# A change to a kernel

A Trainium2 kernel in raw Bass. Each change is traced through the code before it is run; then its result is given, and at the end why.

## The inputs

From the reference program:

~~~python
D_MODEL = 1024
BATCH = 1
SEQ = 256
DEPTH = 2
N_A = DEPTH // 2
N_B = DEPTH - N_A
H_A = 16
NOPE_A = 64
ROPE_A = 32
V_A = 64
Q_LORA = 768
KV_LORA = 256
WIDTH_A = H_A * V_A
QBLOCK = 128
H_B = 16
HD_B = 64
WIDTH_B = H_B * HD_B
MOBA_BLOCK = 256
MOBA_TOPK = 3
QCHUNK = 8
THETA = 10000.0
LN_EPS = 1e-5
RMS_EPS = 1e-6
ALPHA = (2 * DEPTH) ** 0.25
BETA = (8 * DEPTH) ** (-0.25)
DEPTH_2 = 1
EPS = 1e-6
GRID_W = 64
D_MIX = D_MODEL
GLA_HEADS = 4
GLA_DK = 64
GLA_DV = 128
GLA_KEY_WIDTH = GLA_HEADS * GLA_DK
GLA_WIDTH = GLA_HEADS * GLA_DV
GLA_GATE_RANK = 16
GLA_GATE_NORM = 16.0
GLA_CHUNK = 64
ATT_HEADS = 8
ATT_KV_HEADS = 2
ATT_HEAD_DIM = 64
ATT_WIDTH = ATT_HEADS * ATT_HEAD_DIM
ATT_KV_WIDTH = ATT_KV_HEADS * ATT_HEAD_DIM
Q_BLOCK = 128
ROPE_THETA = 10000.0
N_GROUPS = 8
EXPERTS_PER_GROUP = 8
N_EXPERTS = N_GROUPS * EXPERTS_PER_GROUP
TOP_K = 2
D_EXPERT = 512
MOE_BLOCK = 128
D_IN = 2336
_drawn_inputs = setup_inputs
def setup_inputs(seed=0):
    out = dict(first_inputs(seed))
    for name, value in second_inputs(seed + 1).items():
        if name != "x":
            out[name + "_2"] = value
    return out
def setup_inputs(seed=0):
    import zlib
    import numpy as np
    out = dict(_drawn_inputs(seed))
    spreads = {}
    factors = {'mla_q_norm': 8.0,
     'mla_kv_norm': 8.0,
     'gla_up_fwd_bias_2': 3.324,
     'gla_up_bwd_bias_2': 2.951,
     'gla_out_gain_2': 6.815,
     'q_norm_gain_2': 3.028,
     'k_norm_gain_2': 4.171,
     'att_out_gain_2': 3.177,
     'norm2_gain_2': 2.891,
     'b_group_2': 6.954,
     'b_expert_2': 8.0,
     'final_gain_2': 2.834}
    for name, (base, spread) in spreads.items():
        noise = np.random.default_rng([zlib.crc32(name.encode()), seed]).standard_normal(out[name].shape)
        drawn = base * np.exp(spread * noise) if base else spread * noise
        out[name] = __import__('jax').numpy.asarray(drawn.astype(out[name].dtype))
    for name, factor in factors.items():
        out[name] = (out[name] * factor).astype(out[name].dtype)
    return out
~~~

## The kernel

This version passes the check below. Parts that the changes do not touch are left out, as marked.

~~~python
from contextlib import ExitStack
import numpy as np
import concourse.bass as bass
from concourse import mybir
ALU = mybir.AluOpType
ACT = mybir.ActivationFunctionType
AX = mybir.AxisListType
F32 = mybir.dt.float32
F32R = mybir.dt.float32r
BF16 = mybir.dt.bfloat16
I32 = mybir.dt.int32
P = 128
D = 1024
SEQ = 256
TILES = SEQ // P
KD = D // P
# ... lines 17 to 25 left out
RMS_EPS = 1e-6
GH, GDK, GDV = 4, 64, 128
GW = GH * GDK
CHUNK = 64
NCHUNK = SEQ // CHUNK
QH, KVH = 8, 2
NG, EPG = 8, 8
NE = NG * EPG
FE = 512
SLOTS = 32
GROUP = 4
ROUNDS = NE // GROUP
PASSES = SEQ // SLOTS
BIG = 1e30
RING = 6
SLOT = 4096
LAG = 2
BLOCKS = (
# ... lines 44 to 65 left out
def block_of(job):
    name, b, _ = job
    first = min(i for i, x in enumerate(BLOCKS) if x[0] == name)
    return first if name == "mla_w_ukv" else first + b
LAST_JOB = [max(n for n, job in enumerate(JOBS) if block_of(job) == b) for b in range(len(BLOCKS))]
SPLIT = [n for n, block in enumerate(BLOCKS) if block[0] in ("mla_w_in", "moba_w_kv", "moba_w_in", "moba_w_o")]
OUT_B = next(b for b in SPLIT if BLOCKS[b][0] == "moba_w_o")
PAIR = {b: (b % 2 if BLOCKS[b][0] == "mla_w_in" else int(BLOCKS[b][0] == "moba_w_o" and BLOCKS[b][2] > 0))
# ... lines 74 to 85 left out
def shape_constants():
# ... lines 87 to 104 left out
    src, dst = i[:, None], i[None, :]
# ... lines 106 to 108 left out
    out = {
# ... lines 110 to 118 left out
        "iota": np.tile(np.arange(SLOTS), (P, 1)),
# ... lines 120 to 123 left out
    at, out = 0, {}
# ... lines 125 to 128 left out
def build(nc, t):
    where, const_cols = const_layout()
    with ExitStack() as ctx:
        def sb(name, shape, dt=F32):
            return ctx.enter_context(nc.sbuf_tensor(name, shape, dt))
        def sem(name):
            return ctx.enter_context(nc.semaphore(name))
        bank = [ctx.enter_context(nc.psum_tensor(f"bank{i}", [P, 512], F32)) for i in range(8)]
# ... lines 137 to 146 left out
        ring = sb("ring", [P, RING, SLOT])
        ring_lo = shared("ring_lo", [P, RING, SLOT], ring_at)
        consts = sb("consts", [P, const_cols])
        res = sb("res", [P, TILES, D])
# ... lines 151 to 156 left out
        wide = sb("wide", [P, TILES, D])
# ... lines 158 to 160 left out
        early_down = nc.alloc_sbuf_tensor_at("early_down", [P, SLOT], F32, offset=val_at)
# ... lines 162 to 167 left out
        tmp = sb("tmp", [P, 2, 1024])
        small = sb("small", [P, 512])
# ... lines 170 to 179 left out
        rank = sb("rank", [P, TILES, NE])
        gates = sb("gates", [P, TILES, NE])
        largest = sb("largest", [P, 1], I32)
        def const(name):
            a, n = where[name]
            return consts[:, a:a + n]
        ident = const("ident")
# ... lines 187 to 211 left out
        masked = wide[:, :, 512:1024]
        norm2_row, final_row = gate[:, 0, :], gate[:, 1, :]
        extra = qk.rearrange("p (m n) -> p m n", m=2)
        picked = expert_area[:, 0:1024].rearrange("p (c s) -> p c s", c=KD)
        onehot = expert_area[:, 1024:1280].rearrange("p (t s) -> p t s", t=2)
        weighted = expert_area[:, 1280:1536].rearrange("p (t s) -> p t s", t=2)
        back = expert_area[:, 1536:1792]
        act_g = expert_area[:, 1792:1920]
        hidden = expert_area[:, 1920:2048]
        hidden_t = expert_area[:, 2048:2176]
        expert_out = expert_area[:, 2176:3200]
        top_diff = small[:, 172:174]
        g_exp = small[:, 200:216]
# ... lines 225 to 230 stand in the diff
        ident_landed = sem("ident_landed")
        consts_landed = sem("consts_landed")
        gains_landed = sem("gains_landed")
        ln_landed = sem("ln_landed")
        row_landed = sem("row_landed")
        small_landed = sem("small_landed")
        up_zeroed = sem("up_zeroed")
# ... lines 238 to 264 left out
        res_ready = sem("res_ready")
# ... lines 266 to 288 left out
        routing_ready = sem("routing_ready")
        gate_up_landed = [sem(f"gate_up_landed{i}") for i in range(2)]
        down_landed = [sem(f"down_landed{i}") for i in range(2)]
        onehot_ready = sem("onehot_ready")
        picked_in_psum = sem("picked_in_psum")
        picked_ready = sem("picked_ready")
        back_in_psum = sem("back_in_psum")
        back_ready = sem("back_ready")
        hidden_in_psum = sem("hidden_in_psum")
        silu_done = sem("silu_done")
        hidden_ready = sem("hidden_ready")
        hidden_t_in_psum = sem("hidden_t_in_psum")
        hidden_t_ready = sem("hidden_t_ready")
# ... lines 302 to 307 stand in the diff
        dve_chain = sem("dve_chain")
        out_ready = sem("out_ready")
        out_stored = sem("out_stored")
        block = ctx.enter_context(nc.Block())
        TR = {}
        count = 0
        for name, n in (("x", 4), ("gains", 1), ("latents", 4), ("q_a", 8), ("k_a", 8), ("att_a", 32), ("o_a", 4),
# ... lines 315 to 344 left out
        def _(sp):
            sp.dma_start(consts[:, 0:P], t["consts"][:, 0:P]).then_inc(ident_landed, 16)
            x_rows = t["x"].rearrange("b (t p) d -> p (b t) d", p=P)
            w_rows = t["mla_w_in"][0][:, 0:512].rearrange("(c p) n -> p c n", p=P)
            for i in range(4):
                if i < 2:
                    half = slice(512 * i, 512 * i + 512)
                    sp.dma_start(res[:, :, half], x_rows[:, :, half]).then_inc(x_landed[i], 16)
                sp.dma_start(quarter_of(i)[0].rearrange("p (c n) -> p c n", c=2),
                             w_rows[:, 2 * i:2 * i + 2, :]).then_inc(quarter_signal(i), 16)
            def load_small():
                rows = ((GAIN_Q, t["mla_q_norm"], 6), (6, t["mla_kv_norm"], 2), (GAIN_N1, t["norm1_gain_2"], 8),
# ... lines 357 to 359 left out
                for a, src, n in rows:
                    sp.dma_start(gain_rows[a:a + n, :], src[0].rearrange("(r p) -> r p", p=P)).then_inc(gains_landed, 16)
                for dst, src in ((router_b[:, 0:NG], t["b_group_2"]), (router_b[:, NG:], t["b_expert_2"]),
                                 (head_gain[:, 0:HD], t["q_norm_gain_2"]), (head_gain[:, HD:], t["k_norm_gain_2"])):
                    sp.dma_start(dst, src.to_broadcast([P, src.shape[1]])).then_inc(small_landed, 16)
            for b, (name, kc, first, n) in enumerate(BLOCKS):
# ... lines 366 to 368 left out
                if b >= RING:
                    sp.wait_ge(proj_in_psum, LAST_JOB[b - RING] + 1)
# ... lines 371 to 373 left out
                sp.dma_start(dst, src).then_inc(block_landed[slot], 16)
                if b == 2:
                    load_small()
                    sp.dma_start(consts[:, P:], t["consts"][:, P:]).then_inc(consts_landed, 16)
            def load_expert(e, parity, gate_up_free, down_free, dst=None, down_dst=None):
                dst = ring[:, 3 - 3 * parity:5 - 3 * parity, :] if dst is None else dst
                gate_up_free()
                for k, name in enumerate(("w_gate_2", "w_up_2")):
                    src = t[name][0, bass.ds(e, 1)].rearrange("e (p c) f -> p (e c f)", c=KD)
                    sp.dma_start(dst[:, k, :], src).then_inc(gate_up_landed[parity], 16)
                down_free()
                src = t["w_down_2"][0, bass.ds(e, 1)].rearrange("e (a p k) n -> p (e a) (k n)", a=2, k=2)
                down_dst = ring[:, 2 + 3 * parity, :] if down_dst is None else down_dst
                sp.dma_start(down_dst.rearrange("p (a n) -> p a n", a=2), src).then_inc(down_landed[parity], 16)
            def front_done(*slots):
                last = max(b for b in range(len(BLOCKS)) if b % RING in slots)
                return lambda: sp.wait_ge(proj_in_psum, LAST_JOB[last] + 1)
            def hidden_taken(count):
                return lambda: sp.wait_ge(hidden_in_psum, count)
            def down_taken(count):
                return lambda: sp.wait_ge(down_in_psum, count)
            def heads_used():
                sp.wait_ge(scores_in_psum, UNIT0["g"] + UNITS_G)
# ... lines 397 to 424 stand in the diff
                pool.wait_ge(rsqrt_done, n + 1)
                for tile in range(TILES):
                    o = wide[:, tile, 0:512]
                    o3 = o.rearrange("p (h d) -> p h d", h=4)
                    nc.gpsimd.tensor_tensor(o3, o3, r[:, 4 * tile:4 * tile + 4].rearrange(
                        "p (h a) -> p h a", a=1).to_broadcast([P, 4, GDV]), ALU.mult).then_inc(gla_normed, 1)
                    pool.wait_ge(gla_normed, tile + 1)
                    nc.gpsimd.tensor_tensor(o, o, gate[:, tile, 0:512], ALU.mult).then_inc(gla_gated, 1)
            def gate_outputs(kind):
                for n in range(4):
                    group, tile = n // TILES, n % TILES
                    half = slice(512 * group, 512 * group + 512)
                    pool.wait_ge(out_drained, OUT0[kind] + n + 1)
                    nc.gpsimd.tensor_tensor(wide[:, tile, half], wide[:, tile, half], gate[:, tile, half],
# ... lines 439 to 450 left out
        def _(act):
            def split_first(i):
                w, _, hi = quarter_of(i)
                act.wait_ge(quarter_signal(i), 16)
                nc.scalar.copy(hi, w).then_inc(hi_ready, 1)
# ... lines 456 to 465 left out
            def load_row(dst, src, signal):
                act.dma_start(dst, src.rearrange("(a n) -> a n", a=1).to_broadcast([P, src.shape[0]])).then_inc(
# ... lines 468 to 474 left out
            def squares(src, column, spare=tmp[:, 0, :]):
                return nc.scalar.activation(spare[:, 0:src.shape[-1]], src, ACT.Square,
                                            accum_out=small[:, column:column + 1])
            chain = [0]
            def link(ins):
                chain[0] += 1
                ins.then_inc(act_chain, 1)
                act.wait_ge(act_chain, chain[0])
            def split_hi(b, piece):
# ... lines 484 to 486 left out
                before = [x for x in SPLIT if x < b and PAIR[x] == PAIR[b]]
                if before and piece == 0:
                    act.wait_ge(hi_used, SPLIT.index(before[-1]) + 1)
                elif before:
                    act.wait_ge(proj_in_psum, LAST_JOB[before[-1]] + 1)
                nc.scalar.copy(hi, w).then_inc(hi_ready, 1)
# ... lines 493 to 498 left out
            for (_, _, tile), src in drained([("mla_w_in", 0, tile) for tile in range(TILES)]):
                link(squares(src[:, 0:512], 3 * tile))
                nc.scalar.copy(wide[:, tile, 0:512], src[:]).then_inc(proj_in_sbuf, 1)
            for (_, _, tile), src in drained([("mla_w_in", 1, tile) for tile in range(TILES)]):
# ... lines 503 to 505 left out
                nc.scalar.copy(wide[:, tile, 512:1024], src[:]).then_inc(proj_in_sbuf, 1)
            for (_, _, tile), src in drained([("mla_w_in", 2, tile) for tile in range(TILES)]):
                nc.scalar.copy(z_in[:, tile, :], src[:, 0:ROPE])
                nc.scalar.activation(gate[:, tile, 0:384], src[:, 32:416], ACT.Silu).then_inc(proj_in_sbuf, 1)
            for (_, b, tile), src in drained([("mla_w_in", b, tile) for b in (3, 4) for tile in range(TILES)]):
                a = 384 + 320 * (b - 3)
                nc.scalar.activation(gate[:, tile, a:a + 320], src[:, 0:320], ACT.Silu).then_inc(proj_in_sbuf, 1)
# ... lines 513 to 543 left out
            def softmax_units(kind, units):
                for u in range(units):
# ... lines 546 to 552 left out
                    nc.scalar.activation(probs[:, u % 4, 0:keys], score_bank[u % 4][:, 0:keys], ACT.Exp,
                                         bias=neg_max[:, n:n + 1], accum_out=row_sum[:, n:n + 1]).then_inc(
# ... lines 555 to 557 left out
            def drain_output(name, after=lambda tile: None):
                for tile in range(TILES):
                    for b in range(2):
                        src = start_job((name, b, tile))
                        nc.scalar.copy(wide[:, tile, 512 * b:512 * b + 512], src[:]).then_inc(proj_in_sbuf, 1)
                    after(tile)
            def stream_squares(n, tile, spare=tmp[:, 0, :]):
                act.wait_ge(res_ready, n + tile + 1)
                squares(res[:, tile, :], 16 + n + tile, spare).then_inc(sumsq_done, 1)
                act.wait_ge(sumsq_done, n + tile + 1)
# ... lines 568 to 575 left out
            for (_, b, tile), src in drained([("moba_w_kv", b, tile) for b in (2, 3) for tile in range(TILES)]):
                nc.scalar.copy(val[:, tile, 512 * (b - 2):512 * (b - 1)], src[:]).then_inc(proj_in_sbuf, 1)
            drain_heads("moba_w_in", SCALE_B, TR["k_b"] + 4)
            for (_, b, tile), src in drained([("moba_w_in", b, tile) for b in (2, 3) for tile in range(TILES)]):
                nc.scalar.activation(gate[:, tile, 512 * (b - 2):512 * (b - 1)], src[:], ACT.Silu).then_inc(
# ... lines 581 to 590 left out
            drain_output("moba_w_o", lambda tile: stream_squares(2, tile, gate[:, tile, :]))
            for tile in range(TILES):
                src = start_job(("w_in_2", 0, tile))
                nc.scalar.copy(z_in[:, tile, :], src[:, 0:32])
                nc.scalar.copy(att_q[:, tile, 0:384], src[:, 32:416]).then_inc(proj_in_sbuf, 1)
                src = start_job(("w_in_2", 1, tile))
                nc.scalar.copy(att_q[:, tile, 384:512], src[:, 0:128])
                nc.scalar.copy(att_kv[:, tile, :], src[:, 128:384]).then_inc(proj_in_sbuf, 1)
            for tile in range(TILES):
# ... lines 600 to 603 left out
                nc.scalar.activation(log, log, ACT.Ln, bias=const("ones")[:, 0:1]).then_inc(decay_log, 1)
            for tile in range(TILES):
                src = start_job(("w_in_2", 2, tile))
                nc.scalar.mul(gla_qk[:, tile, 0:GW], src[:, 0:GW], GDK ** -0.5)
                nc.scalar.copy(gla_qk[:, tile, GW:512], src[:, GW:512]).then_inc(proj_in_sbuf, 1)
            for tile in range(TILES):
# ... lines 610 to 620 left out
                nc.scalar.copy(val[:, tile, 0:512], src[:]).then_inc(proj_in_sbuf, 1)
            for tile in range(TILES):
                src = start_job(("w_in_2", 4, tile))
                nc.scalar.activation(gate[:, tile, 0:512], src[:], ACT.Silu).then_inc(proj_in_sbuf, 1)
            for tile in range(TILES):
                act.wait_ge(gla_intra, tile + 1)
                nc.scalar.copy(wide[:, tile, 0:512], proj_bank[tile][:]).then_inc(gla_copied, 1)
# ... lines 628 to 631 left out
            load_row(final_row, t["final_gain_2"], row_landed)
            for src, a, n in ((t["w_group_2"], 0, NG), (t["w_expert_2"], NG, NE)):
                act.dma_start(router_w[:, :, a:a + n], src[0].rearrange("(p c) n -> p c n", c=KD)).then_inc(
                    row_landed, 16)
            drain_output("w_out_2", lambda tile: stream_squares(4, tile))
            act.wait_ge(logits_in_psum, 1)
            nc.scalar.copy(small[:, 0:144], proj_bank[0][:, 0:144]).then_inc(proj_in_sbuf, 1)
            act.wait_ge(mask_ready, 1)
# ... lines 640 to 666 stand in the diff
            def link(ins):
                chain[0] += 1
                ins.then_inc(dve_chain, 1)
                dve.wait_ge(dve_chain, chain[0])
            def rsqrt(name):
                n, a, w = RSQRT[name]
                dve.wait_ge(rsqrt_done, n + 1)
                return rstd[:, a:a + w]
            def ask(name, ins):
                ins.then_inc(rsqrt_asked, 1)
            def variances(name):
                n, a, w = RSQRT[name]
                return var[:, a:a + w]
            tr = [0]
            def drain(dst, gain=None, rows=P, width=512):
                n = tr[0]
                dve.wait_ge(tr_in_psum, n + 1)
                src = tr_bank[n % 2][0:rows, 0:width]
# ... lines 685 to 687 left out
                else:
                    blocks = width // P
                    ins = nc.vector.tensor_tensor(dst, src, gain.rearrange("p (c a) -> p c a", a=1).to_broadcast(
# ... lines 691 to 731 left out
            nc.vector.tensor_copy(causal_b[:], const("causal")).then_inc(masks_cast, 1)
# ... lines 733 to 840 left out
            def rms_of_stream(name, first_ready, tile):
                rs, column = f"{name}t{tile}", 16 + first_ready + tile
                dve.wait_ge(sumsq_done, first_ready + tile + 1)
                ask(rs, nc.vector.tensor_scalar(variances(rs), small[:, column:column + 1], 1 / D, RMS_EPS,
                                                ALU.mult, ALU.add))
                return rsqrt(rs)
            def post_norm(layer, name):
                stats = small[:, 128:140].rearrange("p (c s) -> p c s", c=2)
# ... lines 849 to 1024 left out
            for tile in range(TILES):
# ... lines 1026 to 1029 left out
                last.then_inc(res_ready, 1)
# ... lines 1031 to 1072 left out
            first_max(e2, NE, top2, e_is, e_work, best2, hot2)
            nc.vector.tensor_tensor(top_diff, top2, top1, ALU.subtract).then_inc(mask_ready, 1)
            mask = view(768, NE)
            nc.vector.tensor_tensor(mask, hot1, hot2, ALU.add).then_inc(mask_ready, 1)
            dve.wait_ge(gates_exp, 2)
            g_sum = small[:, 180:182]
            link(nc.vector.tensor_reduce(g_sum, g_exp.rearrange("p (t n) -> p t n", t=TILES), AX.X, ALU.add))
            link(nc.vector.tensor_scalar(scal[:, 14:16], ratio, 1.0, None, ALU.add))
# ... lines 1081 to 1083 left out
            nc.vector.tensor_tensor(hot1, hot1, over(scal[:, 16:18], NE), ALU.mult)
            link(nc.vector.tensor_tensor(hot2, hot2, over(scal[:, 18:20], NE), ALU.mult))
            link(nc.vector.tensor_tensor(gates[:], hot1, hot2, ALU.add))
            dve.wait_ge(ranks_in_psum, 1)
            dve.wait_ge(mask_ready, 3)
            link(nc.vector.tensor_tensor(rank[:], proj_bank[1][:, 0:2 * NE].rearrange("p (t n) -> p t n", t=TILES),
                                         mask, ALU.mult))
# ... lines 1091 to 1147 stand in the diff
            def transposes(blocks):
                n = tr[0]
                if n >= 2:
                    pe.wait_ge(tr_in_sbuf, n - 1)
                for i, x in enumerate(blocks):
                    rows, cols = x.shape[0], x.shape[-1]
                    last = nc.tensor.transpose(tr_bank[n % 2][0:cols, P * i:P * i + rows], x, ident[0:rows, 0:rows])
# ... lines 1155 to 1159 left out
            def project(job, between=()):
# ... lines 1161 to 1164 left out
                w = ring[:, b % RING, 0:kc * width].rearrange("p (c n) -> p c n", c=kc)
# ... lines 1166 to 1173 left out
                first = 6 if name == "mla_w_ukv" else 0
# ... lines 1175 to 1381 left out
            def chunk_sums(n):
                way, step = KV_ORDER[n]
                chunk = step if way == 0 else NCHUNK - 1 - step
                tile, rows = chunk // 2, slice(CHUNK * (chunk % 2), CHUNK * (chunk % 2) + CHUNK)
# ... lines 1386 to 1395 left out
            def chunk_scores(j):
                tile, way, odd = j // 4, j // 2 % 2, j % 2
                at = slice(tile * P, tile * P + P)
                rows = slice(GDK * odd, GDK * odd + GDK)
# ... lines 1400 to 1412 left out
            for tile in range(TILES):
# ... lines 1414 to 1418 left out
                for h in range(GH):
                    pair, odd = h // 2, h % 2
                    rows = slice(GDK * odd, GDK * odd + GDK)
# ... lines 1422 to 1457 left out
            for tile in range(TILES):
                pe.wait_ge(routed_ready, tile + 1)
                for half in range(2):
                    transpose_rows(wide, tile, half)
                xt_ready()
                for c in range(KD):
                    last = nc.tensor.matmul(proj_bank[0][:, 72 * tile:72 * tile + 72], xt[:, c, tile * P:tile * P + P],
                                            router_w[:, c, :], start=(c == 0), stop=(c == KD - 1))
            last.then_inc(logits_in_psum, 1)
            pe.wait_ge(mask_ready, 3)
            mask = tmp[:, 0, 768:768 + 2 * NE]
            for n, (first, second) in enumerate((("tri", None), ("ones", "tri"), ("ones", "ones"))):
                dst = proj_bank[1][:, NE * n:NE * n + NE]
                last = nc.tensor.matmul(dst, const(first), mask[:, 0:NE], start=True, stop=second is None)
# ... lines 1472 to 1478 stand in the diff
                        last = nc.tensor.matmul(bank[c // 4][:, P * (c % 4):P * (c % 4) + P],
                                                routed[:, tile, c, :], onehot[:, tile, :], start=(tile == 0),
                                                stop=(tile == TILES - 1))
                    if c % 4 == 3:
                        last.then_inc(picked_in_psum, 1)
                pe.wait_ge(onehot_ready, 3 * n + 3)
# ... lines 1485 to 1538 stand in the diff
    nc = bacc.Bacc("TRN2", target_bir_lowering=False, num_devices=1,
                   dynamic_dma_scratch_size=1024)
    arrays = {name: np.ascontiguousarray(a) for name, a in inputs.items()}
    arrays["consts"] = np.concatenate(list(shape_constants().values()), axis=1)
    t = {name: nc.dram_tensor(f"in_{name}", a.shape, F32, kind="ExternalInput").ap() for name, a in arrays.items()}
    t["out"] = nc.dram_tensor("out_0", inputs["x"].shape, F32, kind="ExternalOutput").ap()
    build(nc, t)
    r = run(nc, [{f"in_{name}": a for name, a in arrays.items()}], core_ids=[0])
    return r.results[0]["out_0"]
~~~

## The check

Each version is built for the chip and then run in the instruction-level simulator with its race detector on. The run must end, and the outputs must be finite and agree with the reference within bounds. A version can fail by a data race, a semaphore race, a deadlock, NaN or inf, wrong values, a read of memory that it has not written, or a refusal by the build. The simulator fills memory that was never written with NaN and refuses most reads of bytes that still belong to an earlier tile.

## Change 1, to the kernel above

~~~diff
--- before.py
+++ after.py
@@ -225,6 +225,10 @@
         ratio = small[:, 216:218]
         g_diff = tmp[:, 0, 48:64]
         routed = wide.rearrange("p t (c k) -> p t c k", c=KD)
+        last_weighted = tmp[:, 0, 0:2 * P].rearrange("p (t s) -> p t s", t=TILES)
+        last_back = tmp[:, 0, 2 * P:4 * P]
+        last_out = onehot.rearrange("p t s -> p (t s)")
+        final_sum = [[bank[0], bank[1]], [bank[5], bank[6]]]
         x_landed = [sem(f"x_landed{i}") for i in range(2)]
         x_hi_drained = sem("x_hi_drained")
         quarter_landed = [sem(f"quarter_landed{i}") for i in range(3)]
@@ -302,6 +306,13 @@
         down_in_psum = sem("down_in_psum")
         down_drained_act = sem("down_drained_act")
         down_drained_dve = sem("down_drained_dve")
+        last_landed = [sem(f"last_landed{i}") for i in range(4)]
+        last_weighted_ready = sem("last_weighted_ready")
+        last_back_in_psum = sem("last_back_in_psum")
+        last_back_ready = sem("last_back_ready")
+        final_in_psum = sem("final_in_psum")
+        final_kept = sem("final_kept")
+        final_squared = sem("final_squared")
         sum_in_psum = sem("sum_in_psum")
         sum_added = sem("sum_added")
         act_chain = sem("act_chain")
@@ -397,28 +408,48 @@
             def front_used_and_landed():
                 front_done(3, 4)()
                 sp.wait_ge(gate_up_landed[0], 32)
-            def load_further_experts(before):
-                with sp.Fori(0, ROUNDS - 1) as r:
+            def load_further_experts(before, rounds):
+                with sp.Fori(0, rounds) as r:
                     for i in range(GROUP):
                         taken = before + GROUP * r + (GROUP - 1 + i)
                         load_expert(GROUP * r + (GROUP + i), i % 2, hidden_taken(taken), down_taken(taken))
+            def load_last_expert():
+                e = NE - 1
+                gate_up = ring[:, 0:2, :].rearrange("p m (c f) -> p m c f", c=KD)
+                hidden_taken(e - 1)()
+                src = t["w_gate_2"][0, e].rearrange("(p c) f -> p c f", c=KD)
+                sp.dma_start(gate_up[:, 0], src).then_inc(last_landed[0], 16)
+                src = t["w_up_2"][0, e].rearrange("(p c) f -> p c f", c=KD)
+                for half in range(2):
+                    at = slice(4 * half, 4 * half + 4)
+                    sp.dma_start(gate_up[:, 1, at], src[:, at]).then_inc(last_landed[half], 16)
+                down_taken(e - 1)()
+                src = t["w_down_2"][0, e].rearrange("(a p k) n -> a p (k n)", a=2, k=2)
+                for half in range(2):
+                    sp.dma_start(ring[:, 5, 2048 * half:2048 * half + 2048], src[half]).then_inc(
+                        last_landed[2 + half], 16)
             load_expert(0, 0, front_done(0, 1), front_done(2), ring[:, 0:2, :])
             load_expert(1, 1, heads_used, front_done(5), extra)
             load_expert(2, 0, front_used_and_landed, lambda: sp.wait_ge(down_landed[0], 16), None, early_down[:])
             sp.wait_ge(gate_up_landed[1], 32)
             load_expert(3, 1, hidden_taken(1), down_taken(2))
-            load_further_experts(0)
+            load_further_experts(0, ROUNDS - 2)
+            for i in range(GROUP - 1):
+                e = NE - GROUP + i
+                load_expert(e, i % 2, hidden_taken(e - 1), down_taken(e - 1))
+            load_last_expert()
             sp.wait_ge(routing_ready, 1)
             most = sp.value_load(largest[0:1, 0:1], min_val=0, max_val=SEQ)
             with sp.If(most > SLOTS):
                 with sp.Fori(1, PASSES) as p:
                     for e in range(GROUP):
                         load_expert(e, e % 2, hidden_taken(NE * p + (e - 1)), down_taken(NE * p + (e - 1)))
-                    load_further_experts(NE * p)
-            for tile in range(TILES):
-                sp.wait_ge(out_ready, tile + 1)
-                sp.dma_start(t["out"][0, tile * P:(tile + 1) * P, :], wide[:, tile, :]).then_inc(out_stored, 16)
-            sp.wait_ge(out_stored, 16 * TILES)
+                    load_further_experts(NE * p, ROUNDS - 1)
+            for n in range(4):
+                tile, half = n // 2, slice(512 * (n % 2), 512 * (n % 2) + 512)
+                sp.wait_ge(out_ready, n + 1)
+                sp.dma_start(t["out"][0, tile * P:(tile + 1) * P, half], wide[:, tile, half]).then_inc(out_stored, 16)
+            sp.wait_ge(out_stored, 16 * 4)
         @block.gpsimd
         def _(pool):
             def scale_gla_heads(r, n):
@@ -640,27 +671,44 @@
             nc.scalar.activation(g_exp, g_diff, ACT.Exp).then_inc(gates_exp, 1)
             act.wait_ge(mask_ready, 2)
             nc.scalar.activation(ratio, top_diff, ACT.Exp).then_inc(gates_exp, 1)
+            def take_picked(n):
+                for half in range(2):
+                    act.wait_ge(picked_in_psum, 2 * n + (half + 1))
+                    nc.scalar.copy(picked[:, 4 * half:4 * half + 4, :],
+                                   bank[half][:].rearrange("p (c s) -> p c s", c=4)).then_inc(picked_ready, 1)
+            def silu_gate(n, i):
+                act.wait_ge(hidden_in_psum, GROUP * n + (i + 1))
+                nc.scalar.activation(act_g, bank[2][:, 0:P], ACT.Silu).then_inc(silu_done, 1)
+            def drain_down(n, i):
+                act.wait_ge(down_in_psum, GROUP * n + (i + 1))
+                nc.scalar.copy(expert_out[SLOTS * i:SLOTS * i + SLOTS, 0:256], bank[4][0:32, 0:256])
+                nc.scalar.copy(expert_out[SLOTS * i:SLOTS * i + SLOTS, 256:512],
+                               bank[4][32:64, 0:256]).then_inc(down_drained_act, 1)
             def expert_rounds(rounds, base):
                 with act.Fori(0, rounds) as r:
-                    for half in range(2):
-                        act.wait_ge(picked_in_psum, 2 * (base + r) + (half + 1))
-                        nc.scalar.copy(picked[:, 4 * half:4 * half + 4, :],
-                                       bank[half][:].rearrange("p (c s) -> p c s", c=4)).then_inc(picked_ready, 1)
+                    take_picked(base + r)
                     for i in range(GROUP):
-                        act.wait_ge(hidden_in_psum, GROUP * (base + r) + (i + 1))
-                        nc.scalar.activation(act_g, bank[2][:, 0:P], ACT.Silu).then_inc(silu_done, 1)
-                        act.wait_ge(down_in_psum, GROUP * (base + r) + (i + 1))
-                        nc.scalar.copy(expert_out[SLOTS * i:SLOTS * i + SLOTS, 0:256], bank[4][0:32, 0:256])
-                        nc.scalar.copy(expert_out[SLOTS * i:SLOTS * i + SLOTS, 256:512],
-                                       bank[4][32:64, 0:256]).then_inc(down_drained_act, 1)
-            expert_rounds(ROUNDS, 0)
+                        silu_gate(base + r, i)
+                        drain_down(base + r, i)
             act.wait_ge(routing_ready, 1)
             most = act.value_load(largest[0:1, 0:1], min_val=0, max_val=SEQ)
+            expert_rounds(ROUNDS - 1, 0)
+            take_picked(ROUNDS - 1)
+            for i in range(GROUP - 1):
+                silu_gate(ROUNDS - 1, i)
+                drain_down(ROUNDS - 1, i)
+            silu_gate(ROUNDS - 1, GROUP - 1)
+            act.wait_ge(down_in_psum, NE)
+            nc.scalar.copy(last_out[:, 0:P], bank[4][:, 0:P]).then_inc(down_drained_act, 1)
             with act.If(most > SLOTS):
                 with act.Fori(1, PASSES) as p:
                     expert_rounds(ROUNDS, ROUNDS * p)
-            for tile in range(TILES):
-                stream_squares(6, tile)
+                act.wait_ge(final_in_psum, 2)
+            act.wait_ge(final_in_psum, 1)
+            for half in range(2):
+                last = nc.scalar.activation(tmp[:, 1, 512 * half:512 * half + 512], final_sum[0][half][:], ACT.Square,
+                                            accum_out=small[:, 144 + half:145 + half])
+            last.then_inc(final_squared, 1)
         @block.vector
         def _(dve):
             chain = [0]
@@ -1091,57 +1139,105 @@
             link(nc.vector.tensor_scalar(rank[:], rank[:], -1.0, None, ALU.add))
             link(nc.vector.tensor_reduce(small[:, 182:183], proj_bank[1][:, 2 * NE:3 * NE], AX.X, ALU.max))
             nc.vector.tensor_copy(largest[:], small[:, 182:183]).then_inc(routing_ready, 1)
-            def expert_rounds(rounds, base):
+            def onehots(r):
+                for tile in range(TILES):
+                    nc.vector.tensor_tensor(
+                        onehot[:, tile, :].rearrange("p (e s) -> p e s", e=GROUP),
+                        const("iota").rearrange("p (e s) -> p e s", e=1).to_broadcast([P, GROUP, SLOTS]),
+                        rank[:, tile, bass.ds(GROUP * r, GROUP)].rearrange("p (e s) -> p e s", s=1).to_broadcast(
+                            [P, GROUP, SLOTS]), ALU.is_equal).then_inc(onehot_ready, 1)
+            def weights(r, n):
+                dve.wait_ge(onehot_ready, 3 * n + 2)
+                for tile in range(TILES):
+                    last = nc.vector.tensor_tensor(
+                        weighted[:, tile, :].rearrange("p (e s) -> p e s", e=GROUP),
+                        onehot[:, tile, :].rearrange("p (e s) -> p e s", e=GROUP),
+                        gates[:, tile, bass.ds(GROUP * r, GROUP)].rearrange("p (e s) -> p e s", s=1).to_broadcast(
+                            [P, GROUP, SLOTS]), ALU.mult)
+                last.then_inc(onehot_ready, 1)
+            def take_back(n):
+                dve.wait_ge(back_in_psum, n + 1)
+                nc.vector.tensor_copy(back, bank[3][:, 0:256]).then_inc(back_ready, 1)
+            def hidden_of(x):
+                dve.wait_ge(silu_done, x + 1)
+                nc.vector.tensor_tensor(hidden, act_g, bank[2][:, P:2 * P], ALU.mult).then_inc(hidden_ready, 1)
+                dve.wait_ge(hidden_t_in_psum, x + 1)
+                nc.vector.tensor_copy(hidden_t, bank[3][:, 256:384]).then_inc(hidden_t_ready, 1)
+            def drain_down(n, i):
+                dve.wait_ge(down_in_psum, GROUP * n + i + 1)
+                nc.vector.tensor_copy(expert_out[SLOTS * i:SLOTS * i + SLOTS, 512:768], bank[4][64:96, 0:256])
+                nc.vector.tensor_copy(expert_out[SLOTS * i:SLOTS * i + SLOTS, 768:1024],
+                                      bank[4][96:128, 0:256]).then_inc(down_drained_dve, 1)
+            def expert_rounds(rounds, base, skipped=0):
                 with dve.Fori(0, rounds) as r:
                     n = base + r
-                    for tile in range(TILES):
-                        nc.vector.tensor_tensor(
-                            onehot[:, tile, :].rearrange("p (e s) -> p e s", e=GROUP),
-                            const("iota").rearrange("p (e s) -> p e s", e=1).to_broadcast([P, GROUP, SLOTS]),
-                            rank[:, tile, bass.ds(GROUP * r, GROUP)].rearrange("p (e s) -> p e s", s=1).to_broadcast(
-                                [P, GROUP, SLOTS]), ALU.is_equal).then_inc(onehot_ready, 1)
-                    dve.wait_ge(onehot_ready, 3 * n + 2)
-                    for tile in range(TILES):
-                        last = nc.vector.tensor_tensor(
-                            weighted[:, tile, :].rearrange("p (e s) -> p e s", e=GROUP),
-                            onehot[:, tile, :].rearrange("p (e s) -> p e s", e=GROUP),
-                            gates[:, tile, bass.ds(GROUP * r, GROUP)].rearrange("p (e s) -> p e s", s=1).to_broadcast(
-                                [P, GROUP, SLOTS]), ALU.mult)
-                    last.then_inc(onehot_ready, 1)
-                    dve.wait_ge(back_in_psum, n + 1)
-                    nc.vector.tensor_copy(back, bank[3][:, 0:256]).then_inc(back_ready, 1)
+                    onehots(r)
+                    weights(r, n)
+                    take_back(n)
                     for i in range(GROUP):
-                        x = GROUP * n + i
-                        dve.wait_ge(silu_done, x + 1)
-                        nc.vector.tensor_tensor(hidden, act_g, bank[2][:, P:2 * P], ALU.mult).then_inc(hidden_ready, 1)
-                        dve.wait_ge(hidden_t_in_psum, x + 1)
-                        nc.vector.tensor_copy(hidden_t, bank[3][:, 256:384]).then_inc(hidden_t_ready, 1)
-                        dve.wait_ge(down_in_psum, x + 1)
-                        nc.vector.tensor_copy(expert_out[SLOTS * i:SLOTS * i + SLOTS, 512:768], bank[4][64:96, 0:256])
-                        nc.vector.tensor_copy(expert_out[SLOTS * i:SLOTS * i + SLOTS, 768:1024],
-                                              bank[4][96:128, 0:256]).then_inc(down_drained_dve, 1)
+                        hidden_of(GROUP * n + i)
+                        drain_down(n, i)
                     for k in range(4):
                         tile, half = k // 2, k % 2
-                        dve.wait_ge(sum_in_psum, 4 * n + (k + 1))
+                        dve.wait_ge(sum_in_psum, 4 * n + (k + 1 - skipped))
                         dst = res[:, tile, 512 * half:512 * half + 512]
                         nc.vector.tensor_tensor(dst, dst, bank[5 + k % 3][:], ALU.add).then_inc(sum_added, 1)
-            expert_rounds(ROUNDS, 0)
-            dve.wait_ge(sum_added, 4 * ROUNDS)
+            def last_round(n):
+                onehots(n)
+                weights(n, n)
+                dve.wait_ge(onehot_ready, 3 * n + 3)
+                for tile in range(TILES):
+                    last = nc.vector.tensor_copy(
+                        last_weighted[:, tile, :].rearrange("p (j s) -> p j s", j=4),
+                        weighted[:, tile, P - SLOTS:P].rearrange("p (j s) -> p j s", j=1).to_broadcast([P, 4, SLOTS]))
+                last.then_inc(last_weighted_ready, 1)
+                take_back(n)
+                for i in range(GROUP):
+                    hidden_of(GROUP * n + i)
+                    if i == 0:
+                        dve.wait_ge(last_back_in_psum, 1)
+                        nc.vector.tensor_copy(last_back, bank[7][:, 0:256]).then_inc(last_back_ready, 1)
+                    if i < GROUP - 1:
+                        drain_down(n, i)
+                dve.wait_ge(down_in_psum, GROUP * n + GROUP)
+                nc.vector.tensor_copy(last_out[:, P:2 * P], bank[4][:, P:2 * P]).then_inc(down_drained_dve, 1)
+            dve.wait_ge(routing_ready, 1)
             most = dve.value_load(largest[0:1, 0:1], min_val=0, max_val=SEQ)
+            expert_rounds(ROUNDS - 1, 0)
+            last_round(ROUNDS - 1)
             with dve.If(most > SLOTS):
+                for tile in range(TILES):
+                    dve.wait_ge(final_in_psum, tile + 1)
+                    for half in range(2):
+                        nc.vector.tensor_copy(res[:, tile, 512 * half:512 * half + 512],
+                                              final_sum[tile][half][:]).then_inc(final_kept, 1)
+                dve.wait_ge(final_kept, 4)
                 with dve.Fori(1, PASSES) as p:
                     dve.wait_ge(onehot_ready, 3 * ROUNDS * p)
                     nc.vector.tensor_scalar(rank[:], rank[:], -float(SLOTS), None, ALU.add).then_inc(rank_moved, 1)
                     dve.wait_ge(rank_moved, p)
                     nc.vector.memset(small[:, 150:151], 0.0)
-                    expert_rounds(ROUNDS, ROUNDS * p)
-                dve.wait_ge(sum_added, 4 * ROUNDS * PASSES)
-            for tile in range(TILES):
-                nc.vector.memset(small[:, 150 + tile:151 + tile], 0.0).then_inc(res_ready, 1)
-            for tile in range(TILES):
-                r = rms_of_stream("final", 6, tile)
-                nc.vector.scalar_tensor_tensor(wide[:, tile, :], res[:, tile, :], r, final_row, ALU.mult,
-                                               ALU.mult).then_inc(out_ready, 1)
+                    expert_rounds(ROUNDS, ROUNDS * p, 4)
+                dve.wait_ge(final_in_psum, 2 * TILES)
+            stats = small[:, 128:140].rearrange("p (c s) -> p c s", c=2)
+            dve.wait_ge(final_in_psum, 2)
+            for half in range(2):
+                last = nc.vector.bn_stats(stats[:, half, :], final_sum[1][half][:])
+            link(last)
+            link(nc.vector.bn_aggr(small[:, 140:142], small[:, 128:140]))
+            dve.wait_ge(final_squared, 1)
+            link(nc.vector.tensor_tensor(small[:, 146:147], small[:, 144:145], small[:, 145:146], ALU.add))
+            ask("finalt0", nc.vector.tensor_scalar(variances("finalt0"), small[:, 146:147], 1 / D, RMS_EPS,
+                                                   ALU.mult, ALU.add))
+            link(nc.vector.scalar_tensor_tensor(small[:, 147:148], small[:, 140:141], small[:, 140:141],
+                                                small[:, 141:142], ALU.mult, ALU.add))
+            ask("finalt1", nc.vector.tensor_scalar(variances("finalt1"), small[:, 147:148], RMS_EPS, None, ALU.add))
+            for tile in range(TILES):
+                r = rsqrt(f"finalt{tile}")
+                for half in range(2):
+                    at = slice(512 * half, 512 * half + 512)
+                    nc.vector.scalar_tensor_tensor(wide[:, tile, at], final_sum[tile][half][:], r, final_row[:, at],
+                                                   ALU.mult, ALU.mult).then_inc(out_ready, 1)
         @block.tensor
         def _(pe):
             tr = [0]
@@ -1472,7 +1568,7 @@
                 if second:
                     last = nc.tensor.matmul(dst, const(second), mask[:, NE:2 * NE], start=False, stop=True)
             last.then_inc(ranks_in_psum, 1)
-            def expert_round(n, first=False):
+            def pick_tokens(n):
                 pe.wait_ge(onehot_ready, 3 * n + 2)
                 for c in range(KD):
                     for tile in range(TILES):
@@ -1485,54 +1581,113 @@
                 for tile in range(TILES):
                     last = nc.tensor.transpose(bank[3][:, P * tile:P * tile + P], weighted[:, tile, :], ident)
                 last.then_inc(back_in_psum, 1)
+            def gate_and_up(i, gate_up, chunks):
+                both = gate_up.rearrange("p m (c a q k) -> p m c a k q", c=KD, a=2, k=2)
+                for c in chunks:
+                    for j in range(4):
+                        last = nc.tensor.matmul(bank[2][SLOTS * j:SLOTS * j + SLOTS, 0:256],
+                                                picked[:, c, SLOTS * i:SLOTS * i + SLOTS],
+                                                both[:, :, c, j // 2, j % 2, :], start=(c == 0),
+                                                stop=(c == KD - 1))
+                if c == KD - 1:
+                    last.then_inc(hidden_in_psum, 1)
+            def transpose_hidden(x):
+                pe.wait_ge(hidden_ready, x + 1)
+                nc.tensor.transpose(bank[3][:, 256:384], hidden, ident).then_inc(hidden_t_in_psum, 1)
+                pe.wait_ge(hidden_t_ready, x + 1)
+            def down(down_w, chunks):
+                w = down_w.rearrange("p (k d) -> p k d", k=4)
+                for k in chunks:
+                    for j in range(4):
+                        last = nc.tensor.matmul(bank[4][SLOTS * j:SLOTS * j + SLOTS, 0:256],
+                                                hidden_t[:, SLOTS * k:SLOTS * k + SLOTS],
+                                                w[:, k, 256 * j:256 * j + 256], start=(k == 0), stop=(k == 3))
+                if k == 3:
+                    last.then_inc(down_in_psum, 1)
+            def down_drained(x):
+                pe.wait_ge(down_drained_act, x)
+                pe.wait_ge(down_drained_dve, x)
+            def expert(n, i, first=False, unsignalled=0):
+                x = GROUP * n + i
+                gate_up = ring[:, 3 - 3 * (i % 2):5 - 3 * (i % 2), :]
+                if first and i < 2:
+                    gate_up = extra if i else ring[:, 0:2, :]
+                pe.wait_ge(gate_up_landed[i % 2], 64 * n + (32 * (i // 2) + 32 - 32 * unsignalled * (i % 2)))
+                gate_and_up(i, gate_up, range(KD))
+                transpose_hidden(x)
+                pe.wait_ge(down_landed[i % 2], 32 * n + (16 * (i // 2) + 16 - 16 * unsignalled * (i % 2)))
+                if i:
+                    down_drained(x)
+                down(early_down if first and i == 2 else ring[:, 2 + 3 * (i % 2), :], range(4))
+            def expert_round(n, first=False, unsignalled=0):
+                pick_tokens(n)
                 pe.wait_ge(picked_ready, 2 * n + 2)
                 for i in range(GROUP):
-                    x = GROUP * n + i
-                    gate_up = ring[:, 3 - 3 * (i % 2):5 - 3 * (i % 2), :]
-                    if first and i < 2:
-                        gate_up = extra if i else ring[:, 0:2, :]
-                    pe.wait_ge(gate_up_landed[i % 2], 64 * n + (32 * (i // 2) + 32))
-                    both = gate_up.rearrange("p m (c a q k) -> p m c a k q", c=KD, a=2, k=2)
-                    for c in range(KD):
-                        for j in range(4):
-                            last = nc.tensor.matmul(bank[2][SLOTS * j:SLOTS * j + SLOTS, 0:256],
-                                                    picked[:, c, SLOTS * i:SLOTS * i + SLOTS],
-                                                    both[:, :, c, j // 2, j % 2, :], start=(c == 0),
-                                                    stop=(c == KD - 1))
-                    last.then_inc(hidden_in_psum, 1)
-                    pe.wait_ge(hidden_ready, x + 1)
-                    nc.tensor.transpose(bank[3][:, 256:384], hidden, ident).then_inc(hidden_t_in_psum, 1)
-                    pe.wait_ge(hidden_t_ready, x + 1)
-                    pe.wait_ge(down_landed[i % 2], 32 * n + (16 * (i // 2) + 16))
-                    if i:
-                        pe.wait_ge(down_drained_act, x)
-                        pe.wait_ge(down_drained_dve, x)
-                    down = (early_down if first and i == 2 else ring[:, 2 + 3 * (i % 2), :]).rearrange("p (k d) -> p k d", k=4)
-                    for k in range(4):
-                        for j in range(4):
-                            last = nc.tensor.matmul(bank[4][SLOTS * j:SLOTS * j + SLOTS, 0:256],
-                                                    hidden_t[:, SLOTS * k:SLOTS * k + SLOTS],
-                                                    down[:, k, 256 * j:256 * j + 256], start=(k == 0),
-                                                    stop=(k == 3))
-                    last.then_inc(down_in_psum, 1)
+                    expert(n, i, first, unsignalled)
                 pe.wait_ge(back_ready, n + 1)
-                pe.wait_ge(down_drained_act, GROUP * n + GROUP)
-                pe.wait_ge(down_drained_dve, GROUP * n + GROUP)
+                down_drained(GROUP * n + GROUP)
                 for k in range(4):
                     tile, half = k // 2, k % 2
                     if k == 3:
-                        pe.wait_ge(sum_added, 4 * n + 1)
+                        pe.wait_ge(sum_added, 4 * n + (1 - 4 * unsignalled))
                     nc.tensor.matmul(bank[5 + k % 3][:], back[:, P * tile:P * tile + P],
                                      expert_out[:, 512 * half:512 * half + 512], start=True,
                                      stop=True).then_inc(sum_in_psum, 1)
+            def last_round(n):
+                pick_tokens(n)
+                pe.wait_ge(last_weighted_ready, 1)
+                pe.wait_ge(sum_added, 4 * n)
+                for tile in range(TILES):
+                    last = nc.tensor.transpose(bank[7][:, P * tile:P * tile + P], last_weighted[:, tile, :], ident)
+                last.then_inc(last_back_in_psum, 1)
+                pe.wait_ge(picked_ready, 2 * n + 2)
+                for i in range(GROUP - 1):
+                    expert(n, i)
+                pe.wait_ge(back_ready, n + 1)
+                down_drained(GROUP * n + GROUP - 1)
+                rows = slice(0, SLOTS * (GROUP - 1))
+                for tile in range(TILES):
+                    for half in range(2):
+                        at = slice(512 * half, 512 * half + 512)
+                        nc.tensor.matmul(final_sum[tile][half][:], ident, res[:, tile, at], start=True, stop=False,
+                                         skip_group_check=True)
+                        nc.tensor.matmul(final_sum[tile][half][:], back[rows, P * tile:P * tile + P],
+                                         expert_out[rows, at], start=False, stop=False, skip_group_check=True)
+                i, x = GROUP - 1, GROUP * n + GROUP - 1
+                for half in range(2):
+                    pe.wait_ge(last_landed[half], 16 * (2 - half))
+                    gate_and_up(i, ring[:, 0:2, :], range(4 * half, 4 * half + 4))
+                transpose_hidden(x)
+                for half in range(2):
+                    pe.wait_ge(last_landed[2 + half], 16)
+                    down(ring[:, 5, :], (2 * half, 2 * half + 1))
+                pe.wait_ge(last_back_ready, 1)
+                down_drained(x + 1)
+                for turn in range(2):
+                    for tile, j in ((0, turn), (0, 2 + turn), (1, 1 - turn), (1, 3 - turn)):
+                        rows = slice(SLOTS * j, SLOTS * j + SLOTS)
+                        last = nc.tensor.matmul(final_sum[tile][j // 2][:, 256 * (j % 2):256 * (j % 2) + 256],
+                                                last_back[rows, P * tile:P * tile + P], last_out[rows, :],
+                                                start=False, stop=(turn == 1), skip_group_check=True)
+                        if turn and j >= 2:
+                            last.then_inc(final_in_psum, 1)
+            pe.wait_ge(routing_ready, 1)
+            most = pe.value_load(largest[0:1, 0:1], min_val=0, max_val=SEQ)
             expert_round(0, first=True)
-            with pe.Fori(1, ROUNDS) as r:
+            with pe.Fori(1, ROUNDS - 1) as r:
                 expert_round(r)
-            most = pe.value_load(largest[0:1, 0:1], min_val=0, max_val=SEQ)
+            last_round(ROUNDS - 1)
             with pe.If(most > SLOTS):
+                pe.wait_ge(final_kept, 4)
                 with pe.Fori(1, PASSES) as p:
                     with pe.Fori(0, ROUNDS) as r:
-                        expert_round(ROUNDS * p + r)
+                        expert_round(ROUNDS * p + r, unsignalled=1)
+                pe.wait_ge(sum_added, 4 * (ROUNDS * PASSES - 1))
+                for tile in range(TILES):
+                    for half in range(2):
+                        last = nc.tensor.matmul(final_sum[tile][half][:], ident, res[:, tile, 512 * half:512 * half + 512],
+                                                start=True, stop=True)
+                    last.then_inc(final_in_psum, 1)
 def kernel(**inputs):
     import concourse.bacc as bacc
     from concourse.bass_utils import run_bass_kernel_spmd as run
~~~

### Trace

1. Hunks in order.
- Views: `last_weighted` (tmp[:,0,0:256]), `last_back` (tmp[:,0,256:512]), `last_out` (aliases `onehot`), `final_sum` = banks 0,1 and 5,6.
- New semaphores: `last_landed[0..3]`, `last_weighted_ready`, `last_back_in_psum`, `last_back_ready`, `final_in_psum`, `final_kept`, `final_squared`.
- SP: expert 63 loaded in pieces into ring 0:2 and 5; four output DMAs.
- ACT: round 15 unrolled, copy into `last_out[:, 0:P]`, squares from banks 0,1.
- DVE: `last_round`, `bn_stats` on banks 5,6, final scaling from PSUM.
- PE: `last_round` sums into `final_sum`; `value_load` moved up.

2. SP loads. `load_further_experts(0, 14)` covers experts 4..59, each e waiting `hidden_taken(e-1)`; the static loop covers 60..62. Odd experts normally use `ring[:, 0:2]` and slot 5, so 63 lands where 61 was. `hidden_taken(62)` and `down_taken(62)` mean expert 61 (count 62) is finished. Closed.

3. `last_landed`. [0] receives the gate matrix and the first half of up: 32. [1] receives 16. PE waits `16 * (2 - half)` = 32, then 16, each the full total. Chunks 0..3 need gate plus up[:, 0:4]; chunks 4..7 need the rest. Down: `src[half]` goes to columns 2048*half, and k = 2*half, 2*half+1 cover those columns of `(k d)` with d=1024. This matches the `(a n)` layout of `load_expert`.

4. Ordinary counts in round 15: i=0 waits `gate_up_landed[0]` 992 = 31 even experts × 32; i=1 waits [1] 992 (experts 1..61, 31 of them); i=2 waits 1024. With `unsignalled=1`, n=16, i=1 waits 1024 = 992+32. These agree. `sum_in_psum` ends pass one at 60; DVE at n=16, k=0 waits 64+1-4 = 61. The final `sum_added` is 60+7×64 = 508 = 4×127.

5. bank 7. Round 14 writes it at k=2 and DVE reads it. The transposes follow `pe.wait_ge(sum_added, 4 * n)` = 60, which also covers `res` and banks 5,6 for the identity matmuls. DVE reads bank 7 after `last_back_in_psum`.

6. tmp reuse. `last_weighted` covers `g_diff` (48:64); ACT read that before `gates_exp`, which DVE waited on. `mask` at 768:896 is outside 0:512. The copy reads `weighted` after `onehot_ready` 48. tmp[:,1] earlier users are left out; every engine has passed `routing_ready` by then.

7. Does `last_out` overwrite `onehot` under a reader? ACT writes columns 0:128 after `down_in_psum` 64. PE's pick matmuls precede it on PE, and the Trainium skill, page TensorE, states that matmuls complete in program order. DVE's `weights` read ended at `onehot_ready` 48, which PE waited on. In the extra passes, `onehots` rewrites it after `final_in_psum` 2. No unordered access here.

8. Drain of expert 63. ACT reads `bank[4][:, 0:P]` and DVE reads `bank[4][:, P:2 * P]`, both released by the same count: `act.wait_ge(down_in_psum, NE)` and `dve.wait_ge(down_in_psum, GROUP * n + GROUP)` = 64. Both span partitions 0..127. In ordinary drains ACT takes partitions 0:64 and DVE 64:128, so the quadrants differ. Here all four quadrants are shared.

9. Is there any order between those two copies? ACT's previous instruction is `silu_gate(15, 3)`; its next wait is on `down_in_psum` only. DVE's previous work is `hidden_of(63)`; it also waits only on `down_in_psum`. Neither waits on `down_drained_act` or `down_drained_dve`. The Trainium skill, page PSUM, states that two engines on one bank × quadrant collide, a ScalarE read against a VectorE read included, even at disjoint columns, and that colliding readers get wrong data. This is a bank conflict on the path that always runs.

10. Accumulation into banks 0,1,5,6. Banks 0,1 were emptied at `picked_ready` 32, which PE waits on. The identity matmul has `start=True` over the whole bank and sets all 512 columns on four quadrants. `back[0:96]` against `expert_out[0:96]` adds experts 60..62 after `back_ready` 16 and `down_drained(63)`. Expert 63's gate, up and down matmuls start groups in banks 2 and 4 only, so the bits survive.

11. Values of the tail. bank 4 partitions 32j..32j+31 hold slots, columns 256j onward of the output. `last_back` rows 32j hold four copies of expert 63's weights. The destination is bank j//2, columns 256*(j%2). Every (tile, j) appears once over the two turns. The arithmetic agrees.

12. Row tiles in the tail. Turn 0: bank 0 (rows 0), bank 1 (rows 64), bank 5 (rows 32), bank 6 (rows 96). Turn 1: bank 0 (rows 32), bank 1 (rows 96), bank 5 (rows 0), bank 6 (rows 64). Bank 0 is thus written from row tiles 0 and 32 with no wait between turns. The first matmul of turn 1 shares its row tile with turn 0's third, so it queues behind work that started after the bank 0 write. For bank 6, rows 96 then rows 64, similar queueing holds through the bank 1 matmul on rows 96. This is timing, not a semaphore; a possible second conflict, later than step 9.

13. `final_in_psum`. `turn and j >= 2` fires on (0,3) and (1,2): 1 means tile 0 done, 2 means both. ACT reads banks 0,1 after 1, while PE still writes 5,6. DVE's `bn_stats` reads 5,6 after 2. DVE reads banks 0,1 after `final_squared` 1. One PSUM input per DVE instruction.

14. If `most > 32`: ACT's `final_in_psum` 2 inside the `If` is already met by pass one, so its squares could read banks 0,1 before the re-copy, which raises the count to 3. With 512 assignments over 64 experts, mean 8, and biases scaled by 7 to 8, the largest count cannot be formed from the printed lines. This race would come last.

15. Statistics. mean² + var from `bn_aggr` gives the mean square for tile 1; small 144:148 is written before it is read, through `final_squared` and `link`. Four `out_ready` increments meet four SP waits. The lines defining `RSQRT` and its server are left out.

16. Forecast. The copies of steps 8 and 9 are released by one increment, touch the same bank and quadrants from ACT and DVE, and nothing orders them; this lies on the unconditional path and precedes steps 12 and 14. Counts and values otherwise close. The version is expected to fail by a PSUM bank conflict on bank 4.

Verdict before the run: it fails with a data race (chance of passing: 35 in 100).

### Result

The version failed with a data race.

~~~text
PsumBankConflict: PSUM bank conflict (core 0): Activation READ(bank4) and the earlier DVE READ(bank4) both use PSUM bank 4, partitions 0-31, and nothing orders them: the earlier instruction is DVE instruction #952 and engine Activation is only synchronized with DVE instructions through #951.
Prior Instruction I-2305 : DVE TensorCopy wait:S[down_in_psum]>=64 out=[dt.float32@expert_area_51_set+1152:[[4096, 128], [1, 128]]] in=[dt.float32@bank4_set+128:[[512, 128], [1, 128]]]  update:S[down_drained_dve]++1
Current Instruction I-1049 : ACT TensorCopy wait:S[down_in_psum]>=64 out=[dt.float32@expert_area_51_set+1024:[[4096, 128], [1, 128]]] in=[dt.float32@bank4_set:[[512, 128], [1, 128]]]  update:S[down_drained_act]++1
~~~

## Trying a fix

Steps 8 and 9 found it: DVE #952 and Activation, both released by `down_in_psum` 64, read bank 4 on partitions 0-31. A repair can give the two copies disjoint quadrants, as ordinary drains have. Step 14's `final_in_psum` 2 is also mended: tile 0's re-copy gives 3.

~~~diff
--- before.py
+++ after.py
@@ -700,9 +700,9 @@
             silu_gate(ROUNDS - 1, GROUP - 1)
             act.wait_ge(down_in_psum, NE)
-            nc.scalar.copy(last_out[:, 0:P], bank[4][:, 0:P]).then_inc(down_drained_act, 1)
+            nc.scalar.copy(last_out[0:64, :], bank[4][0:64, 0:256]).then_inc(down_drained_act, 1)
             with act.If(most > SLOTS):
                 with act.Fori(1, PASSES) as p:
                     expert_rounds(ROUNDS, ROUNDS * p)
-                act.wait_ge(final_in_psum, 2)
+                act.wait_ge(final_in_psum, 3)
             act.wait_ge(final_in_psum, 1)
             for half in range(2):
@@ -1201,5 +1201,5 @@
                         drain_down(n, i)
                 dve.wait_ge(down_in_psum, GROUP * n + GROUP)
-                nc.vector.tensor_copy(last_out[:, P:2 * P], bank[4][:, P:2 * P]).then_inc(down_drained_dve, 1)
+                nc.vector.tensor_copy(last_out[64:128, :], bank[4][64:128, 0:256]).then_inc(down_drained_dve, 1)
             dve.wait_ge(routing_ready, 1)
             most = dve.value_load(largest[0:1, 0:1], min_val=0, max_val=SEQ)
~~~

ACT now reads quadrants 0 and 1, DVE quadrants 2 and 3; together they still fill all of `last_out`, and PE waits for both before the tail. Earlier readers of `onehot` finish before `down_in_psum` 64. Waiting for 3 adds no cycle, since PE's re-copy needs nothing from ACT's squares. The counts stay as they were. The remaining risk is a hidden second fault, chiefly the row tiles of step 12 or the left-out `RSQRT` lines. Chance of passing: 82 in 100.

The patched version failed with a data race.

~~~text
PsumBankConflict: PSUM bank conflict (core 0): PE WRITE(bank0) and the earlier PE WRITE(bank0) both use PSUM bank 0, partitions 0-31, and nothing orders them: the earlier instruction is PE instruction #5173 and engine PE is only synchronized with PE instructions through #5172. PSUM collision: two Tensor Engine matmuls from different row tiles (stationary operands at SBUF partitions 0 and 32, tiling mode 32x128) write the same PSUM bank quadrant (partitions 0-127 and 0-127) without ordering. The PE array runs different row tiles of one tiling mode concurrently; on trn2 this is NRT error 1004 (PSUM_COLLISION) at 4 or more fp32 columns per matmul and silently wrong sums at 1-2 columns. Order the two with a semaphore wait, or put them on different banks. (neuron-cc's scheduler fences such pairs, in a pass concourse does not run; Tile serializes the accesses to each PSUM bank.)
[cut]
~~~

### A second try, on top of the first

The bank 4 conflict no longer shows; the one that step 12 called possible, which the first patch left open, now does. In the tail, `last_back[rows, ...]` starts at partition 0 for bank 0 in turn 0 and at 32 in turn 1, the message's two stationary operands. The cut text lists no instructions, but #5173, one beyond the synchronized #5172, is likely the tail's first matmul, since `down_drained(x + 1)` orders everything before it. No wait stands between the turns. Bank 1 has rows 64 then 96, bank 5 rows 32 then 0, bank 6 rows 96 then 64. The change's two-turn loop set this off. Within a turn the four banks differ, so one completion wait between turns, on turn 0's last matmul, covers all four pairs. Other banks would undo the joint sum.

~~~diff
--- before.py
+++ after.py
@@ -314,4 +314,5 @@
         final_kept = sem("final_kept")
         final_squared = sem("final_squared")
+        final_turned = sem("final_turned")
         sum_in_psum = sem("sum_in_psum")
         sum_added = sem("sum_added")
@@ -1672,4 +1673,7 @@
                         if turn and j >= 2:
                             last.then_inc(final_in_psum, 1)
+                    if turn == 0:
+                        last.then_inc(final_turned, 1)
+                        pe.wait_ge(final_turned, 1)
             pe.wait_ge(routing_ready, 1)
             most = pe.value_load(largest[0:1, 0:1], min_val=0, max_val=SEQ)
~~~

Matmuls complete in program order, so the increment on turn 0's fourth matmul covers the other three, and turn 1 starts only after it. The tail runs once, so the count 1 is exact, and PE waits only for its own earlier work: no deadlock. `final_in_psum` keeps its counts and turn 0's matmul had no increment before. One more semaphore is needed, likely within the 256 on the core, of which some are reserved. What remains is a fault behind this one, in the final statistics or the left-out lines. Chance of passing: 86 in 100.

The patched version passed the check.

The run confirms that the wait between the turns removes the row-tile conflict, and both cures are real in the simulator; the patched version was not run on a chip. It gives up the overlap of turn 0's last matmuls with turn 1's first. A separate wait for each bank's pair was another place. The hunk `act.wait_ge(final_in_psum, 3)` was never tested alone, and whether its branch ran is not shown, so it is not proven.

## Why change 1 failed

Two rules decide the case, both from the Trainium skill, page PSUM. Two engines must not use one bank × quadrant at once, reads and disjoint columns included. The drains in the passing kernel share one wait too, but were protected by partition: ACT reads 0:64, DVE 64:128. On a chip the page reports status 1004 and wrong read data for overlapping reads (not run here).

The second rule concerns TensorE alone: matmuls from different row tiles of one tiling mode must not write one bank × quadrant at once. Program order is not enough there; a wait on the earlier matmul's completion is. Before the change the sums took `back[:, ...]` and `expert_out[:, ...]` whole, all 128 rows, so no two row tiles met in a bank.

The trace in hindsight. Steps 8 and 9 decided the first failure, naming the exact pair and the rule. The counts 992, 1024, 61, 508, 48 and 32 recompute, as does the bank and row order of step 12.

Step 12 named the pair of the second failure, but its queueing argument for the order between the turns did not stand: the second run reports the bank 0 pair as unordered, and the patched version closes it with a wait. That step was right to say that the order was timing and not a semaphore.

Step 6 rested on left-out users of `tmp[:, 1]`, and its claim that every engine has passed `routing_ready` is not shown for Pool, whose printed lines hold no such wait. Step 15 rested on the left-out `RSQRT` lines. Step 14's wait is raised to 3 in the patched version, but no run shows the fault, since the value of `most` is not printed.

To carry over. When a PSUM drain is shared between ScalarE and VectorE on one semaphore count, check that the two reads lie in different banks or different 32-partition quadrants, or that a wait orders one after the other; a split by columns does not separate them.
